# A change to a kernel

A Trainium2 kernel in Tile. Each change is traced through the code before it is run; then its result is given, and at the end why.

## The inputs

From the reference program:

~~~python
D_MODEL = 1024
BATCH = 1
SEQ = 256
DEPTH = 2
D_FF = 2816
A_GROUPS = 4
A_GROUP_DIM = 128
A_WIDTH = A_GROUPS * A_GROUP_DIM
SGU_CHUNK = 128
B_HEADS = 8
HEAD_DIM = 64
B_WIDTH = B_HEADS * HEAD_DIM
MIX_WIDTH = A_WIDTH + B_WIDTH
IN_WIDTH = 2 * A_WIDTH + 3 * B_WIDTH
DILATED_BRANCHES = ((128, 1), (512, 4), (2048, 16))
HALF_STEPS = 64
ATT_BLOCK = 64
ROPE_THETA = 10000.0
POOL_WINDOWS = (2, 4, 8, 16)
POOL_GROUP_DIM = D_MODEL // len(POOL_WINDOWS)
N_EVEN = (DEPTH + 1) // 2
N_ODD = DEPTH // 2
RMS_EPS = 1e-6
NEG_BIG = -1e30
kernel_name = 'hybrid_sgu_dilated_pool_encoder'
_drawn_inputs = setup_inputs
def setup_inputs(seed: int = 0) -> dict:
    key = jax.random.key(seed)
    ks = jax.random.split(key, 20)
    def nrm(k, shape, sc):
        return jax.random.normal(k, shape, jnp.float32) * sc
    def gain(k, shape):
        return 1.0 + 0.02 * jax.random.normal(k, shape, jnp.float32)
    return {
        'x': nrm(ks[0], (BATCH, SEQ, D_MODEL), 1.0),
        'ffn1_norm': gain(ks[1], (DEPTH, D_MODEL)),
        'ffn1_w_gate': nrm(ks[2], (DEPTH, D_MODEL, D_FF), D_MODEL ** -0.5),
        'ffn1_w_up': nrm(ks[3], (DEPTH, D_MODEL, D_FF), D_MODEL ** -0.5),
        'ffn1_w_down': nrm(ks[4], (DEPTH, D_FF, D_MODEL), D_FF ** -0.5),
        'mix_norm': gain(ks[5], (DEPTH, D_MODEL)),
        'even_w_in': nrm(ks[6], (N_EVEN, D_MODEL, IN_WIDTH), D_MODEL ** -0.5),
        'sgu_norm': gain(ks[7], (N_EVEN, A_GROUPS, A_GROUP_DIM)),
        'sgu_w_spatial': nrm(ks[8], (N_EVEN, A_GROUPS, SGU_CHUNK, SGU_CHUNK), SGU_CHUNK ** -0.5),
        'sgu_b_spatial': 1.0 + 0.1 * jax.random.normal(ks[9], (N_EVEN, A_GROUPS, SGU_CHUNK), jnp.float32),
        'attn_q_norm': gain(ks[10], (N_EVEN, HEAD_DIM)),
        'attn_k_norm': gain(ks[11], (N_EVEN, HEAD_DIM)),
        'even_w_out': nrm(ks[12], (N_EVEN, MIX_WIDTH, D_MODEL), MIX_WIDTH ** -0.5),
        'pool_w_group': nrm(ks[13], (N_ODD, len(POOL_WINDOWS), POOL_GROUP_DIM, POOL_GROUP_DIM), POOL_GROUP_DIM ** -0.5),
        'pool_scale': gain(ks[14], (N_ODD, D_MODEL)),
        'ffn2_norm': gain(ks[15], (DEPTH, D_MODEL)),
        'ffn2_w_gate': nrm(ks[16], (DEPTH, D_MODEL, D_FF), D_MODEL ** -0.5),
        'ffn2_w_up': nrm(ks[17], (DEPTH, D_MODEL, D_FF), D_MODEL ** -0.5),
        'ffn2_w_down': nrm(ks[18], (DEPTH, D_FF, D_MODEL), D_FF ** -0.5),
    }
def setup_inputs(seed=0):
    import zlib
    import numpy as np
    out = dict(_drawn_inputs(seed))
    spreads = {}
    factors = {'ffn1_norm': 4.648,
     'mix_norm': 2.925,
     'sgu_norm': 7.097,
     'attn_q_norm': 8.0,
     'attn_k_norm': 8.0,
     'pool_scale': 5.034,
     'ffn2_norm': 6.144}
    for name, (base, spread) in spreads.items():
        noise = np.random.default_rng([zlib.crc32(name.encode()), seed]).standard_normal(out[name].shape)
        drawn = base * np.exp(spread * noise) if base else spread * noise
        out[name] = __import__('jax').numpy.asarray(drawn.astype(out[name].dtype))
    for name, factor in factors.items():
        out[name] = (out[name] * factor).astype(out[name].dtype)
    return out
~~~

## The kernel

This version passes the check below.

~~~python
import math
from collections import deque
from contextlib import ExitStack
import concourse.bass as bass
import concourse.tile as tile
from concourse import mybir
from concourse._compat import with_exitstack
F32 = mybir.dt.float32
F32R = mybir.dt.float32r
AF = mybir.ActivationFunctionType
OP = mybir.AluOpType
AX = mybir.AxisListType
P = 128
D = 1024
S = 256
FF = 2816
KD = D // P
KF = FF // P
NT = S // P
HEADS = 8
HD = 64
GROUPS = 4
EPS = 1e-6
BRANCHES = ((128, 1), (512, 4), (2048, 16))
HALF_STEPS = 64
WINDOWS = (2, 4, 8, 16)
CT = 16
STEP = 4
UNIT = CT * P
RAW = 6
SPLIT = 4
WARM = 20
KM = 5
EXTRA_AT = 2 * 33 + 33 + 14 + 1
PLAN = "HHSHSHSH"
V_NORM = 0
V_POOL = 48
V_SGU = 56
V_N = 60
class Task:
    def __init__(self, eng, fn, deps=(), can=None, urgent=False):
        self.eng, self.fn, self.deps, self.can, self.urgent = eng, fn, deps, can, urgent
        self.end = None
    def expected(self):
        return self.end if self.end is not None else max((d.expected() for d in self.deps), default=0.0) + 0.8
    def ready(self):
        t = 0.0
        for d in self.deps:
            if d.end is None:
                return None
            t = max(t, d.end + (0.08 if d.eng != self.eng else 0.0))
        if self.can:
            c = self.can()
            if c is None:
                return None
            t = max(t, c)
        return t
class Order:
    def __init__(self, nc):
        self.nc = nc
        self.t = 0.0
        self.clock = {"V": 0.0, "A": 0.0, "G": 0.0, "Q": 0.0}
        self.late = {e: [] for e in self.clock}
        self.late["E"] = []
        self.stream = {e: deque() for e in self.clock}
        self.lost = []
    def task(self, eng, fn, *deps, can=None, urgent=False):
        t = Task(eng, fn, deps, can, urgent)
        self.late[eng].append(t)
        return t
    def emit(self, t, ready):
        if t.eng == "E":
            t.fn()
            t.end = self.t + 0.1
        else:
            self.clock[t.eng] = max(self.clock[t.eng], ready)
            t.fn()
            t.end = self.clock[t.eng] + (2.0 if t.eng == "Q" else 0.0)
    def emit_now(self, t):
        self.late[t.eng].remove(t)
        self.emit(t, t.ready())
    def step(self, e):
        now = self.clock[e]
        for i, t in enumerate(self.late[e]):
            r = t.ready()
            if r is not None and r <= now:
                del self.late[e][i]
                self.emit(t, r)
                return
        if self.stream[e]:
            r = self.stream[e][0].ready()
            soon = any(t.urgent and t.expected() - 0.8 < now + 1.2 for t in self.late[e])
            if r is not None and r <= now and not soon:
                self.emit(self.stream[e].popleft(), r)
                return
        self.clock[e] = now + 0.05
    def run(self):
        while True:
            e = min(self.clock, key=self.clock.get)
            if self.clock[e] < self.t:
                self.step(e)
                continue
            for i, t in enumerate(self.late["E"]):
                r = t.ready()
                if r is not None and r <= self.t:
                    del self.late["E"][i]
                    self.emit(t, r)
                    break
            else:
                return
    def wait(self, done, what):
        t = self.t
        while not done():
            self.t += 0.05
            self.run()
            assert self.t < t + 100, what
        if self.t > t:
            self.lost.append((t, self.t - t, what))
    def need(self, task, what=""):
        if task is not None:
            self.wait(lambda: task.end is not None and task.end <= self.t, what)
class Engine:
    def __init__(self, order, eng, key):
        self.order, self.eng, self.key = order, eng, key
    def __getattr__(self, name):
        f, o, key = getattr(self.eng, name), self.order, self.key
        def call(*args, **kw):
            n = max([math.prod(a.shape[1:]) for a in (*args, *kw.values()) if hasattr(a, "shape")], default=0)
            if key == "E":
                m = kw["rhs"] if "rhs" in kw else args[1]
                n = math.prod(m.shape[1:])
                if name == "transpose":
                    o.t += 0.11
                elif m.dtype == F32R:
                    o.t += max(0.12, 0.013 + n / 2.4e3)
                else:
                    o.t += max(0.11, n / 600)
            elif key == "V":
                o.clock[key] += 0.16 + n / 960
            elif key == "A":
                o.clock[key] += 0.21 + n / 1230
            elif key == "G":
                o.clock[key] += 0.4 + n / 350
            else:
                o.clock[key] += n / 760 + 0.05
            return f(*args, **kw)
        return call
class Slots:
    def __init__(self, tiles):
        self.free = [(0.0, i, t) for i, t in enumerate(tiles)]
    def can(self):
        return min(self.free)[0] if self.free else None
    def get(self):
        s = min(self.free)
        self.free.remove(s)
        return s[1:]
    def put(self, s, t):
        self.free.append((t, *s))
class Unit:
    ok = None
class Weights:
    def __init__(self, order, engines, src, raw, split):
        self.o, self.src = order, src
        self.V, self.A, self.Q = engines
        self.raw, self.split = Slots(raw), Slots(split)
    def add(self, eng, fn, *deps, can=None):
        t = Task(eng, fn, deps, can)
        self.o.stream[eng].append(t)
        return t
    def load(self, parts):
        u = Unit()
        def fn():
            u.raw = self.raw.get()
            for put, src in parts:
                self.Q.dma_start(put(u.raw[1]), src)
        u.load = self.add("Q", fn, can=self.raw.can)
        u.value = u.load
        return u
    def high(self, u, src, view):
        def fn():
            u.slot = self.split.get()
            u.h, u.l = u.slot[1]
            self.A.activation(view(u.h), view.raw(src.raw[1]), AF.Copy)
        u.hi = self.add("A", fn, src.value, can=self.split.can)
    def low(self, u, src, view, last):
        def fn():
            self.V.tensor_sub(view(u.l), view.raw(src.raw[1]), view(u.h).bitcast(F32))
            if last:
                self.raw.put(src.raw, self.o.clock["V"])
        u.ok = self.add("V", fn, u.hi)
        return u
    def sum(self, a, b, hold, last=()):
        def fn():
            x = a.raw[1]
            self.V.tensor_add(x, x, b.raw[1])
            for u in last:
                self.raw.put(u.raw, self.o.clock["V"])
        a.value = self.add("V", fn, a.value, b.value, *hold)
    def done(self, u):
        self.split.put(u.slot, self.o.t)
class Plain:
    def __call__(self, t):
        return t
    def raw(self, t):
        return t
class Rows:
    def __call__(self, t):
        return t.rearrange("p (k q n) -> p q k n", k=4, q=4)
    def raw(self, t):
        return t.rearrange("p (q k n) -> p q k n", q=4, k=4)
PLAIN, ROWS = Plain(), Rows()
class Blocks:
    def __init__(self, weights, units):
        self.W, self.units = weights, units
        self.pos = 0
        self.tasks = {}
    def at(self, step, *tasks):
        self.tasks.setdefault(step, []).extend(tasks)
    def boundary(self):
        for f in self.tasks.pop(self.pos // STEP, []):
            f()
        self.W.o.run()
    def take(self, n=1):
        if self.pos % CT == 0:
            if self.pos:
                self.W.done(self.units.popleft())
        if self.pos % STEP == 0:
            self.boundary()
        u, o = self.units[0], self.pos % CT
        if o == 0:
            self.W.o.need(u.ok, "weights")
        assert o % STEP + n <= STEP
        self.pos += n
        return u.h[:, o * P:(o + n) * P], u.l[:, o * P:(o + n) * P]
    def close(self):
        assert self.pos % CT == 0 and len(self.units) == 1
        self.W.done(self.units.popleft())
@with_exitstack
def tile_encoder(ctx: ExitStack, tc: tile.TileContext, x, w, vecs, qk_gain, w_sp, b_sp, rope, mask, pool_op, eye, out):
    nc = tc.nc
    cst = ctx.enter_context(tc.tile_pool(name="cst", bufs=1))
    tmp = ctx.enter_context(tc.tile_pool(name="tmp", bufs=2))
    tiny = ctx.enter_context(tc.tile_pool(name="tiny", bufs=4))
    t2k_pool = ctx.enter_context(tc.tile_pool(name="t2k_pool", bufs=8))
    psum_a = ctx.enter_context(tc.tile_pool(name="psum_a", bufs=4, space=bass.MemoryType.PSUM))
    psum_b = ctx.enter_context(tc.tile_pool(name="psum_b", bufs=4, space=bass.MemoryType.PSUM))
    raws = [cst.tile([P, UNIT], F32, name=f"raw{i}") for i in range(RAW)]
    splits = [tuple(cst.tile([P, UNIT], F32R, name=f"w{p}{i}") for p in "hl") for i in range(SPLIT)]
    xh = cst.tile([P, KD, S], F32R, name="xh")
    xl = cst.tile([P, KD, S], F32R, name="xl")
    xg = cst.tile([P, KD, S], F32, name="xg")
    shared = ctx.enter_context(tc.tile_pool(name="shared", bufs=1))
    ctx.enter_context(tc.manual_schedule())
    O = Order(nc)
    V, A, G = Engine(O, nc.vector, "V"), Engine(O, nc.scalar, "A"), Engine(O, nc.gpsimd, "G")
    E, Q = Engine(O, nc.tensor, "E"), Engine(O, nc.sync, "Q")
    W = Weights(O, (V, A, Q), w, raws, splits)
    task, need = O.task, O.need
    def f32(ap):
        return ap.bitcast(F32)
    def t2k(a, b):
        return t2k_pool.tile([P, a, b], F32, name="t2k")
    def bank():
        return psum_a.tile([P, 512], F32, name="bank")
    def bank2():
        return psum_b.tile([P, 512], F32, name="bank2")
    def gate_up(c0, f0, half, gu):
        a = (2 * half + gu) * 512
        return W.load([(lambda t: t.rearrange("p (f n) -> p f n", f=4),
                        w[c0 + f0:c0 + f0 + 4, :, a:a + 512].rearrange("f p n -> p f n"))])
    def gate_and_up(c0, f0, half):
        parts = []
        for f in range(2):
            src = w[c0 + f0 + f, :, half * 1024:half * 1024 + 1024].rearrange("p (g n) -> p g n", g=2)
            parts.append((lambda t, f=f: t.rearrange("p (g f n) -> p g f n", g=2, f=2)[:, :, f], src))
        return W.load(parts)
    def down_blocks(c0, f0, n, d0, dn):
        parts = []
        for d in range(dn):
            s = (d0 + d) * KF + f0
            done = 0
            while done < n:
                c, b = divmod(s + done, CT)
                m = min(n - done, CT - b)
                o = (d * n + done) * P
                parts.append((lambda t, o=o, m=m: t[:, o:o + m * P], w[c0 + KF + c, :, b * P:(b + m) * P]))
                done += m
        return W.load(parts)
    def plain(u, view=PLAIN):
        W.high(u, u, view)
        return W.low(u, u, view, True)
    def derived(src):
        u = Unit()
        W.high(u, src, ROWS)
        return u
    def ffn_stream(c0, first):
        f, before, f0 = [], [], 0
        for j, kind in enumerate(PLAN):
            u = {"f0": f0}
            f.append(u)
            if kind == "H":
                u["rows"] = [plain(gate_and_up(c0, f0, half), ROWS) if j or not first else Unit() for half in range(2)]
                if j + 1 < len(PLAN):
                    u["down"] = [b() for b in before]
            else:
                b11, b12 = gate_up(c0, f0, 0, 0), gate_up(c0, f0, 0, 1)
                b21, b22 = gate_up(c0, f0, 1, 0), gate_up(c0, f0, 1, 1)
                u["b11"], u["b21"], u["b22"] = b11, b21, b22
                W.high(b11, b11, ROWS)
                W.low(b11, b11, ROWS, False)
                W.sum(b11, b12, (b11.hi, b11.ok))
                W.high(b21, b21, ROWS)
                W.low(b21, b21, ROWS, False)
                t1 = u["t1"] = derived(b11)
                W.low(t1, b11, ROWS, False)
                W.sum(b11, b22, (t1.hi, t1.ok))
                t2 = u["t2"] = derived(b11)
                W.sum(b12, b22, ())
                W.low(t2, b11, ROWS, False)
                W.high(b22, b22, ROWS)
                W.low(b22, b22, ROWS, True)
                W.sum(b11, b21, (t2.hi, t2.ok), last=(b21,))
                t3 = u["t3"] = derived(b12)
                W.low(t3, b12, ROWS, True)
                down = [before[0]()]
                t4 = u["t4"] = derived(b11)
                W.low(t4, b11, ROWS, True)
                u["down"] = down + [b() for b in before[1:]]
            n = 2 if kind == "H" else 4
            later = [lambda d0=d0, n=n, f0=f0: plain(down_blocks(c0, f0, n, d0, CT // n)) for d0 in range(0, KD, CT // n)]
            if j + 1 < len(PLAN):
                before = later
            f0 += n
        f.append([b() for b in before + later])
        return f
    def chunk_stream(c0, n):
        return deque(plain(W.load([(lambda t: t, w[c]) ])) for c in range(c0, c0 + n))
    vec = cst.tile([P, V_N], F32, name="vec")
    X = cst.tile([P, KD, S], F32, name="X")
    ident = cst.tile([P, P], F32, name="ident")
    maskn = cst.tile([P, NT, S], F32, name="maskn")
    acc = cst.tile([P, 2, S], F32, name="acc")
    for_tables = {}
    wsp = cst.tile([P, GROUPS, P], F32, name="wsp")
    bsp = cst.tile([P, GROUPS, P], F32, name="bsp")
    units = [ffn_stream(0, True), chunk_stream(33, 14), ffn_stream(47, False), ffn_stream(80, False),
             chunk_stream(113, 1), ffn_stream(114, False)]
    def first_pieces(units):
        pieces = {}
        def load(q, half, k0, k1):
            u = units[half]
            if k0 == 0:
                u.raw, u.pieces = W.raw.get(), {}
            rows = u.raw[1].rearrange("p (g f k n) -> p g f k n", g=2, f=2, k=4)
            for f in range(2):
                src = w[f, :, 1024 * half:1024 * half + 1024].rearrange("p (g k n) -> p g k n", g=2, k=4)
                q.dma_start(rows[:, :, f, k0:k1], src[:, :, k0:k1])
        def split(half, k0, k1, *deps):
            u = units[half]
            k = slice(k0, k1)
            def high():
                if k0 == 0:
                    u.slot = W.split.get()
                    u.h, u.l = u.slot[1]
                A.activation(ROWS(u.h)[:, :, k], ROWS.raw(u.raw[1])[:, :, k], AF.Copy)
            def low():
                V.tensor_sub(ROWS(u.l)[:, :, k], ROWS.raw(u.raw[1])[:, :, k], f32(ROWS(u.h)[:, :, k]))
                if k1 == 4:
                    W.raw.put(u.raw, O.clock["V"])
            u.ok = task("V", low, task("A", high, *deps))
            for i in range(k0, k1):
                u.pieces[i] = u.ok
        def now(fn):
            t = task("Q", fn)
            O.emit_now(t)
            return t
        n = Norm(0)
        weights = {}
        now(lambda: Q.dma_start(vec, vecs))
        for i in range(4):
            half, k0, k1 = ((0, 0, 1), (0, 1, 4), (1, 0, 2), (1, 2, 4))[i]
            a = now(lambda: Q.dma_start(X[:, 2 * i:2 * i + 2], x[:, 2 * i:2 * i + 2]))
            b = now(lambda: load(nc.scalar if half == 0 else Q, half, k0, k1))
            n.first_pair(i, a)
            split(half, k0, k1, b)
        now(lambda: Q.dma_start(ident, eye))
        for i in range(4):
            n.first_gain(i, n.ok[i])
            n.square(i, n.ok[i])
        return n
    ones = cst.tile([P, 1], F32, name="ones")
    nc.gpsimd.memset(ones, 1.0)
    warm = tmp.tile([P, S], F32R, name="sq")
    zero = tmp.tile([P, S], F32, name="sq")
    nc.vector.memset(zero, 0.0)
    nc.scalar.activation(warm, zero, AF.Copy)
    ps = bank2()
    for _ in range(WARM):
        nc.tensor.matmul(ps[:, :S], lhsT=warm[:, :P], rhs=warm, start=True, stop=True)
    mhalf = cst.tile([P, 16], F32, name="mhalf")
    nc.gpsimd.memset(mhalf, -0.5)
    tab = cst.tile([P, 2, 2, NT, HD], F32, name="tab")
    def mixer_loads():
        Q.dma_start(maskn, mask)
        trig = for_tables["trig"] = tmp.tile([P, 2, NT, HD], F32, name="sq")
        gain = for_tables["gain"] = tmp.tile([P, 2, HD], F32, name="sq")
        Q.dma_start(trig, rope)
        Q.dma_start(gain, bass.AP(tensor=qk_gain.tensor, offset=qk_gain.offset, ap=[[0, P], [HD, 2], [1, HD]]))
        Q.dma_start(wsp, w_sp)
        Q.dma_start(bsp, bass.AP(tensor=b_sp.tensor, offset=b_sp.offset, ap=[[0, P], [P, GROUPS], [1, P]]))
    def rope_tables():
        h = HD // 2
        trig, gain = for_tables["trig"], for_tables["gain"]
        for j, f in ((0, -1.0), (1, 8.0)):
            g = gain[:, j, :]
            for t in range(NT):
                for what, dst, src in ((0, slice(0, HD), slice(0, HD)), (1, slice(0, h), slice(h, HD)),
                                       (1, slice(h, HD), slice(0, h))):
                    V.scalar_tensor_tensor(tab[:, j, what, t, dst], trig[:, what, t, dst], f, g[:, src],
                                           op0=OP.mult, op1=OP.mult)
    class Norm:
        def __init__(self, index):
            self.g = V_NORM + KD * index
            self.h, self.l = xh, xl
            self.acc = acc
            self.ok, self.gained, self.summed = [], [], []
        def pair(self, i, *deps):
            p = slice(2 * i, 2 * i + 2)
            def gain_by():
                for k in (2 * i, 2 * i + 1):
                    A.activation(xg[:, k], X[:, k], AF.Copy, scale=vec[:, self.g + k:self.g + k + 1])
            a = task("A", gain_by, *deps, urgent=True)
            self.gained.append(a)
            h = task("A", lambda: A.activation(self.h[:, p], xg[:, p], AF.Copy), a, urgent=True)
            self.ok.append(task("V", lambda: V.tensor_sub(self.l[:, p], xg[:, p], f32(self.h[:, p])), h, urgent=True))
            self.square(i, a)
        def first_pair(self, i, *deps):
            k2 = (2 * i, 2 * i + 1)
            def high():
                for k in k2:
                    A.activation(self.h[:, k], X[:, k], AF.Copy, scale=vec[:, self.g + k:self.g + k + 1])
            def low():
                for k in k2:
                    V.scalar_tensor_tensor(self.l[:, k], X[:, k], vec[:, self.g + k:self.g + k + 1], f32(self.h[:, k]),
                                           op0=OP.mult, op1=OP.subtract)
            self.ok.append(task("V", low, task("A", high, *deps)))
        def first_gain(self, i, *deps):
            def gain_by():
                for k in (2 * i, 2 * i + 1):
                    A.activation(xg[:, k], X[:, k], AF.Copy, scale=vec[:, self.g + k:self.g + k + 1])
            self.gained.append(task("A", gain_by, *deps))
        def square(self, i, *deps):
            sq = []
            def square():
                sq.append(self.acc if i == 0 else tmp.tile([P, 2, S], F32, name="sq"))
                A.activation(sq[0], X[:, 2 * i:2 * i + 2], AF.Square)
            t = task("A", square, *deps)
            if i in (1, 2):
                t = task("V", lambda: V.tensor_add(self.acc, self.acc, sq[0]), t)
            self.summed.append(t)
            if i == 3:
                self.last = sq
        def sums(self, ps):
            for t in range(NT):
                for j, a in enumerate((self.acc, self.acc, self.last[0], self.last[0])):
                    E.matmul(ps[:, t:t + 1], lhsT=a[:, j % 2, t * P:(t + 1) * P], rhs=ones, start=j == 0, stop=j == 3)
        def mean(self, ps):
            self.v = tmp.tile([P, NT], F32, name="v")
            V.tensor_scalar(self.v, ps[:, :NT], 1.0 / D, EPS, op0=OP.mult, op1=OP.add)
        def columns(self):
            for t in self.summed:
                need(t, "squares")
            ps = bank2()
            self.sums(ps)
            self.mean(ps)
            self.col = rsqrt(self.v, NT)()
        def columns_soon(self, ring):
            s = {}
            def sums():
                s[0] = ring.get()
                self.sums(s[0][1])
            def mean():
                self.mean(s[0][1])
                ring.put(s[0], O.clock["V"])
            def root():
                s[1] = rsqrt(self.v, NT)
            def refine():
                self.col = s[1]()
                self.half = tmp.tile([P, 2, NT], F32, name="half")
                for i, f in enumerate((0.5, -0.5)):
                    V.tensor_scalar(self.half[:, i], self.col, f, None, op0=OP.mult)
            a = task("E", sums, *self.summed, can=ring.can)
            b = task("V", mean, a)
            self.cols = task("V", refine, task("G", root, b))
        def rows(self):
            ps = bank2()
            for t in range(NT):
                E.matmul(ps[:, t * P:(t + 1) * P], lhsT=self.col[:, t:t + 1].to_broadcast([P, P]), rhs=ident,
                         start=True, stop=True)
            self.row = tmp.tile([P, 2, S], F32, name="sq")[:, 0]
            A.activation(self.row, ps[:, :S], AF.Copy)
        def combine(self):
            a11, a12 = xg[:, :4, :P], xg[:, 4:, :P]
            a21, a22 = xg[:, :4, P:], xg[:, 4:, P:]
            made = []
            combos = self.sums_of_x = shared.tile([P, 8, 4, P], F32R, name="combos")
            def add(make, *deps):
                i = len(made)
                s = []
                def fn():
                    s.append(t2k(4, P))
                    make(s[0])
                v = task("V", fn, *deps, *self.gained)
                h = task("A", lambda: A.activation(combos[:, 2 * i], s[0], AF.Copy), v)
                l = task("V", lambda: V.tensor_sub(combos[:, 2 * i + 1], s[0], f32(combos[:, 2 * i])), h)
                made.append(l)
                return s, v
            s1, v1 = add(lambda s: V.tensor_sub(s, a22, a21))
            s2, v2 = add(lambda s: V.scalar_tensor_tensor(s, s1[0], -1.0, a11, op0=OP.mult, op1=OP.subtract), v1)
            add(lambda s: V.tensor_sub(s, a11, a21))
            add(lambda s: V.scalar_tensor_tensor(s, s2[0], -1.0, a12, op0=OP.mult, op1=OP.subtract), v2)
            self.combos = made
    def rsqrt(v, n):
        y = tmp.tile([P, n], F32, name="rs_y")
        G.tensor_tensor(y, v, mhalf[:, :n], op=OP.pow)
        def refine():
            a = tmp.tile([P, n], F32, name="rs_a")
            V.scalar_tensor_tensor(a, y, -0.5, y, op0=OP.mult, op1=OP.mult)
            V.tensor_mul(a, a, v)
            r = tmp.tile([P, n], F32, name="rs_r")
            V.scalar_tensor_tensor(r, a, 1.5, y, op0=OP.add, op1=OP.mult)
            return r
        return refine
    def mm3(ps, wh, wl, xh, xl, first, last):
        E.matmul(ps, lhsT=wh, rhs=xh, start=first, stop=False)
        E.matmul(ps, lhsT=wh, rhs=xl, start=False, stop=False)
        E.matmul(ps, lhsT=wl, rhs=xh, start=False, stop=last)
        O.run()
    def mm3x(ps, xh, xl, wh, wl, first, last, more=False):
        E.matmul(ps, lhsT=xh, rhs=wh, start=first, stop=False, skip_group_check=more)
        E.matmul(ps, lhsT=xh, rhs=wl, start=False, stop=False, skip_group_check=more)
        E.matmul(ps, lhsT=xl, rhs=wh, start=False, stop=last, skip_group_check=more)
        O.run()
    def ffn(n, f, nxt, store=False, soon=(), after_last_sums=None):
        accs = [bank() for _ in range(4)]
        ring = Slots([bank2() for _ in range(4)])
        def ring_get():
            O.wait(lambda: ring.free, "a bank")
            return ring.get()
        n.columns_soon(ring)
        yb = shared.tile([P, 2, 2, 4, S], F32R, name="yb")
        tok = [slice(t * P, (t + 1) * P) for t in range(NT)]
        def rows(u, k):
            c = slice(k * 512, (k + 1) * 512)
            return u.h[:, c], u.l[:, c]
        def act(src, t, *deps, free=None):
            g = []
            def fn():
                g.append(t2k(1, src().shape[1])[:, 0])
                A.activation(g[0], src(), AF.Silu, scale=n.col[:, t:t + 1])
                if free:
                    ring.put(free(), O.clock["A"])
            return g, task("A", fn, n.cols, *deps)
        def gated(g, src, t, sign, *deps, free=None):
            def fn():
                V.scalar_tensor_tensor(g[0], src(), n.half[:, sign, t:t + 1], g[0], op0=OP.mult, op1=OP.mult)
                if free:
                    ring.put(free(), O.clock["V"])
            return task("V", fn, *deps)
        def turned(buf, ys):
            s = {}
            def turn():
                s[0] = ring.get()
                for i, (y, c, _, _, _) in enumerate(ys):
                    E.transpose(s[0][1][:, i * P:(i + 1) * P], y[0][:, c:c + P], ident)
            def part(h):
                if len({t for _, _, _, _, t in ys}) == 1:
                    return yb[:, buf, h, :, tok[ys[0][4]]], s[0][1].rearrange("p (k s) -> p k s", k=4)
                return yb[:, buf, h, :2], s[0][1].rearrange("p (k s) -> p k s", k=2)
            def high():
                a, b = part(0)
                A.activation(a, b, AF.Copy)
            def low():
                (h, b), (l, _) = part(0), part(1)
                V.tensor_sub(l, b, f32(h))
                ring.put(s[0], O.clock["V"])
            a = task("E", turn, *[d for _, _, d, _, _ in ys], can=ring.can)
            return task("V", low, task("A", high, a))
        def whole(buf, g, t, d):
            return turned(buf, [(g, k * P, d, k, t) for k in range(4)])
        started = [False] * 4
        def down(part, u, d0, dn, d1=0, dn1=KD, last=None):
            buf, ys, nf = part
            need(u.ok, "down weights")
            for y in ys:
                need(y, "y")
            for d in range(d0, d0 + dn):
                o = d % 2 * S
                ps = accs[d // 2]
                for k in range(nf):
                    c = ((d - d1) * nf + k) * P
                    first = not started[d // 2]
                    started[d // 2] = True
                    mm3(ps[:, o:o + S], u.h[:, c:c + P], u.l[:, c:c + P], yb[:, buf, 0, k], yb[:, buf, 1, k], first,
                        last is not None and o > 0 and k == nf - 1)
                if last and o:
                    last(d // 2)
            if d + 1 == d1 + CT // nf:
                W.done(u)
        def downs(i):
            if prev and i < len(u["down"]):
                dn = CT // prev[2]
                down(prev, u["down"][i], i * dn, dn, i * dn)
        def product(ps, a, b, first=False, more=False):
            need(b.ok, "weights")
            for k in range(4):
                mm3x(ps[1], a[0][:, k], a[1][:, k], *rows(b, k), first and k == 0, k == 3, more)
            W.done(b)
        def x_part(half, t):
            return [p[:, 4 * half:4 * half + 4, tok[t]] for p in (n.h, n.l)]
        def plain_chunk(u, buf):
            ps = [ring_get() for _ in range(NT)]
            for k in range(KD):
                b = u["rows"][k // 4]
                need(n.ok[k // 2], "x")
                need(b.pieces[k % 4] if hasattr(b, "pieces") else b.ok, "weights")
                for t in range(NT):
                    mm3x(ps[t][1], n.h[:, k, tok[t]], n.l[:, k, tok[t]], *rows(b, k % 4), k == 0, k == KD - 1)
                if k % 4 == 3:
                    W.done(b)
            ys = []
            for t in range(NT):
                g, a = act(lambda t=t: ps[t][1][:, :2 * P], t)
                ys.append((g, gated(g, lambda t=t: ps[t][1][:, 2 * P:], t, 0, a, free=lambda t=t: ps[t])))
            return [turned(buf, [(ys[t][0], k * P, ys[t][1], k, t) for k in range(2) for t in range(NT)])]
        def seven(u, buf):
            def combo(i):
                need(n.combos[i], "sums of x")
                return n.sums_of_x[:, 2 * i], n.sums_of_x[:, 2 * i + 1]
            def keep(ps, *deps):
                s = []
                def fn():
                    s.append(t2k(1, 512)[:, 0])
                    A.activation(s[0], ps[1], AF.Copy)
                return s, task("A", fn, *deps)
            def add(s, ps, dep, free=True):
                def fn():
                    V.tensor_add(s[0], s[0], ps[1])
                    if free:
                        ring.put(ps, O.clock["V"])
                return task("V", fn, dep)
            pa, pc, pb = ring_get(), ring_get(), ring_get()
            product(pa, x_part(0, 0), u["b11"], True)
            base, got1 = keep(pa)
            product(pc, combo(0), u["t1"], True)
            q5, got5 = keep(pc)
            product(pb, x_part(1, 0), u["b21"], True)
            g0, a0 = act(lambda: base[0], 0, add(base, pb, got1))
            need(got1, "the copied bank")
            product(pa, combo(1), u["t2"], False, True)
            u2, got2 = keep(pa)
            need(got5, "the copied bank")
            product(pc, combo(3), u["b22"], False, True)
            c12 = add(u2, pc, got2)
            made = [whole(buf, g0, 0, gated(g0, lambda: u2[0], 0, 1, a0, c12))]
            need(got2, "the copied bank")
            product(pa, combo(2), u["t3"], False, True)
            c22 = add(q5, pa, got5, False)
            downs(0)
            need(c22, "the read bank")
            product(pa, x_part(1, 1), u["t4"], False, True)
            g1, a1 = act(lambda: pa[1], 1, free=lambda: pa)
            made.append(whole(buf, g1, 1, gated(g1, lambda: q5[0], 1, 1, a1, c22)))
            downs(1)
            return made
        prev = None
        for j, kind in enumerate(PLAN):
            u, buf = f[j], j % 2
            if kind == "H":
                made = plain_chunk(u, buf)
                if j == 0:
                    n.combine()
                    for fn in soon:
                        fn()
                if j + 1 < len(PLAN):
                    downs(0)
                    downs(1)
            else:
                made = seven(u, buf)
            prev, older = (buf, made, 2 if kind == "H" else 4), prev
            if after_last_sums and "S" not in PLAN[j + 1:]:
                after_last_sums()
                after_last_sums = None
        m = Norm(nxt) if nxt is not None else None
        stored = []
        def finish(i):
            p = slice(2 * i, 2 * i + 2)
            t = task("V", lambda: V.tensor_add(X[:, p], X[:, p], accs[i].rearrange("p (d s) -> p d s", d=2)), urgent=True)
            if m:
                m.pair(i, t)
            if store:
                stored.append(task("Q", lambda: Q.dma_start(out[:, p], X[:, p]), t))
        n0 = CT // older[2]
        for i in range(5):
            if i < 4:
                d = 2 * i
                down(older, f[-1][d // n0], d, 2, d // n0 * n0)
            if i:
                down(prev, f[-1][-1], 2 * i - 2, 2, last=finish)
        for t in stored:
            need(t)
        return m
    def natural(n, B):
        ps = [bank() for _ in range(NT)]
        for k in range(KD):
            need(n.ok[k // 2], "x")
            wh, wl = B.take(4)
            for t in range(NT):
                s = slice(t * P, (t + 1) * P)
                mm3x(ps[t], n.h[:, k, s], n.l[:, k, s], wh, wl, k == 0, k == KD - 1)
        return ps
    def even_mixer(n, units, nxt):
        B = Blocks(W, units)
        arena = shared.tile([P, 4096], F32, name="combos")
        cat = shared.tile([P, 2, KD, S], F32R, name="yb")
        ch, cl = cat[:, 0], cat[:, 1]
        used = [0]
        def keep(*shape):
            size = math.prod(shape)
            a = arena[:, used[0]:used[0] + size]
            used[0] += size
            return a.rearrange("p (a b) -> p a b", a=shape[0]) if len(shape) == 2 else a
        qT, kT = keep(4, S), keep(4, S)
        vv = [keep(512) for _ in range(NT)]
        gv = [keep(512) for _ in range(NT)]
        u = xg[:, :GROUPS]
        def at(step, *tasks):
            B.at(step, *tasks)
        def gated(ps, step):
            ss = tmp.tile([P, NT, GROUPS], F32, name="ss")
            sq, r = {}, {}
            def act_t(t):
                A.activation(gv[t], ps[t], AF.Gelu, scale=n.col[:, t:t + 1])
                sq[t] = t2k(GROUPS, P)
                A.activation(sq[t].rearrange("p g d -> p (g d)"), gv[t], AF.Square)
            def sum_t(t):
                V.tensor_reduce(ss[:, t, :], sq[t], op=OP.add, axis=AX.X)
            def root():
                v = tmp.tile([P, NT * GROUPS], F32, name="ssv")
                V.tensor_scalar(v, ss.rearrange("p t g -> p (t g)"), 1.0 / P, EPS, op0=OP.mult, op1=OP.add)
                r[0] = rsqrt(v, NT * GROUPS)
            def refine():
                r[0] = r[0]().rearrange("p (t g) -> p t g", t=NT)
            def mul_t(t):
                g3 = gv[t].rearrange("p (g d) -> p g d", g=GROUPS)
                V.tensor_mul(g3, g3, r[0][:, t, :, None].to_broadcast([P, GROUPS, P]))
            at(step, lambda: act_t(0))
            at(step + 1, lambda: act_t(1), lambda: sum_t(0))
            at(step + 2, lambda: sum_t(1))
            at(step + 3, root)
            at(step + 5, refine, lambda: mul_t(0))
            at(step + 6, lambda: mul_t(1))
        def prepare(ps, j, dst, step):
            ss = tmp.tile([P, NT, HEADS], F32, name="ss")
            z, sq, m, r, pt = {}, {}, {}, {}, {}
            h = HD // 2
            def act_t(t):
                z[t] = t2k(HEADS, HD)
                A.activation(z[t].rearrange("p h d -> p (h d)"), ps[t], AF.Copy, scale=n.col[:, t:t + 1])
                sq[t] = t2k(HEADS, HD)
                A.activation(sq[t].rearrange("p h d -> p (h d)"), ps[t], AF.Square, scale=n.col[:, t:t + 1])
            def sum_t(t):
                V.tensor_reduce(ss[:, t, :], sq[t], op=OP.add, axis=AX.X)
                m[t] = t2k(HEADS, HD)
                for a, b in ((slice(0, h), slice(h, HD)), (slice(h, HD), slice(0, h))):
                    G.tensor_tensor(m[t][:, :, a], z[t][:, :, b],
                                            tab[:, j, 1, t, None, a].to_broadcast([P, HEADS, h]), op=OP.mult)
            def cos_t(t):
                V.tensor_mul(z[t], z[t], tab[:, j, 0, t, None, :].to_broadcast([P, HEADS, HD]))
            def add_t(t):
                V.tensor_add(z[t], z[t], m[t])
            def root():
                v = tmp.tile([P, NT * HEADS], F32, name="ssv")
                V.tensor_scalar(v, ss.rearrange("p t h -> p (t h)"), 1.0, HD * EPS, op0=OP.mult, op1=OP.add)
                r[0] = rsqrt(v, NT * HEADS)
            def refine():
                r[0] = r[0]().rearrange("p (t h) -> p t h", t=NT)
            def mul_t(t):
                V.tensor_mul(z[t], z[t], r[0][:, t, :, None].to_broadcast([P, HEADS, HD]))
            def turn(t):
                b = bank2()
                for i in range(4):
                    E.transpose(b[:, i * P:(i + 1) * P],
                                        z[t][:, 2 * i:2 * i + 2, :].rearrange("p h d -> p (h d)"), ident)
                A.activation(dst[:, :, t * P:(t + 1) * P], b.rearrange("p (i s) -> p i s", i=4), AF.Copy)
            at(step, lambda: act_t(0))
            at(step + 1, lambda: act_t(1), lambda: sum_t(0))
            at(step + 2, lambda: sum_t(1))
            at(step + 3, root, lambda: cos_t(0))
            at(step + 4, lambda: add_t(0))
            at(step + 5, lambda: cos_t(1))
            at(step + 6, lambda: add_t(1))
            at(step + 7, refine, lambda: mul_t(0))
            at(step + 8, lambda: mul_t(1))
            at(step + 10, lambda: turn(0), lambda: turn(1))
        def spatial(g, step):
            a = {}
            def mix():
                ps = bank2()
                for t in range(NT):
                    E.matmul(ps[:, t * P:(t + 1) * P], lhsT=gv[t][:, g * P:(g + 1) * P], rhs=wsp[:, g, :],
                                     start=True, stop=True)
                m = t2k(NT, P)
                V.scalar_tensor_tensor(m, ps[:, :S].rearrange("p (t s) -> p t s", t=NT),
                                               vec[:, V_SGU + g:V_SGU + g + 1],
                                               bsp[:, g, None, :].to_broadcast([P, NT, P]), op0=OP.mult, op1=OP.add)
                a[0] = t2k(1, S)[:, 0]
                V.tensor_mul(a[0], u[:, g], m.rearrange("p t s -> p (t s)"))
                A.activation(ch[:, g], a[0], AF.Copy)
            at(step, mix)
            at(step + 1, lambda: V.tensor_sub(cl[:, g], a[0], f32(ch[:, g])))
        def pair(i, step):
            halves = (slice(0, HD), slice(HD, P))
            p, st, pt = {}, {}, {}
            def scores():
                ps = [bank() for _ in halves]
                for t in range(NT):
                    for j, b in enumerate(halves):
                        E.matmul(ps[j][:, t * S:(t + 1) * S], lhsT=qT[b, i, t * P:(t + 1) * P],
                                         rhs=kT[b, i, :], start=True, stop=True)
                for j in range(2):
                    st[j] = tiny.tile([P, 3, NT], F32, name="st")
                    p[j] = t2k(NT, S)
                    for t in range(NT):
                        V.tensor_tensor_reduce(out=p[j][:, t], in0=ps[j][:, t * S:(t + 1) * S], in1=maskn[:, t],
                                                       scale=1.0, scalar=3e38, op0=OP.add, op1=OP.min,
                                                       accum_out=st[j][:, 0, t:t + 1])
                        A.activation(p[j][:, t], p[j][:, t], AF.Exp, scale=-1.0, bias=st[j][:, 0, t:t + 1],
                                             accum_out=st[j][:, 1, t:t + 1])
            def scale(j):
                V.reciprocal(st[j][:, 2], st[j][:, 1])
                for t in range(NT):
                    V.tensor_scalar(p[j][:, t], p[j][:, t], st[j][:, 2, t:t + 1], None, op0=OP.mult)
            def turn(j):
                pt[j] = t2k(NT, S)
                ps = bank()
                for c in range(NT):
                    for t in range(NT):
                        o = c * S + t * P
                        E.transpose(ps[:, o:o + P], p[j][:, t, c * P:(c + 1) * P], ident)
                A.activation(pt[j].rearrange("p c s -> p (c s)"), ps, AF.Copy)
            def output():
                ps = bank()
                for c in range(NT):
                    for j, b in enumerate(halves):
                        h = 2 * i + j
                        E.matmul(ps[b, :S], lhsT=vv[c][:, h * HD:(h + 1) * HD], rhs=pt[j][:, c, :],
                                         start=c == 0, stop=c == NT - 1)
                k = GROUPS + i
                A.activation(ch[:, k], ps[:, :S], AF.Copy)
                V.tensor_sub(cl[:, k], ps[:, :S], f32(ch[:, k]))
            at(step, scores)
            at(step + 1, lambda: scale(0), lambda: scale(1))
            at(step + 2, lambda: turn(0))
            at(step + 3, lambda: turn(1))
            at(step + 4, output)
        at(8, n.columns)
        at(13, n.rows)
        prepare(natural(n, B), 1, kT, 9)
        prepare(natural(n, B), 0, qT, 16)
        gated(natural(n, B), 24)
        for g in range(GROUPS):
            ps = bank2()
            for k in range(KD):
                wh, wl = B.take()
                mm3(ps[:, :S], wh, wl, n.h[:, k], n.l[:, k], k == 0, k == KD - 1)
            def gate(g=g, ps=ps):
                t = t2k(1, S)[:, 0]
                V.tensor_mul(t, ps[:, :S], n.row)
                A.activation(u[:, g], t, AF.Gelu)
            at(26 + 2 * g, gate)
        for g in range(GROUPS):
            spatial(g, 33 + 2 * g)
        one = tmp.tile([P, 1], F32, name="one")
        at(36, lambda: A.activation(one, ones, AF.Exp))
        psv = []
        for t in range(NT):
            at(40, lambda t=t: A.activation(vv[t], psv[t], AF.Copy, scale=n.col[:, t:t + 1]))
        for i in range(HEADS // 2):
            pair(i, 39 + 2 * i)
        psv += natural(n, B)
        m = Norm(nxt)
        B.boundary()
        ps = [bank2() for _ in range(KD // 2)]
        for k in range(KM):
            for d in range(KD):
                wh, wl = B.take()
                o = d % 2 * S
                mm3(ps[d // 2][:, o:o + S], wh, wl, ch[:, k], cl[:, k], k == 0 and o == 0, False)
        for i in range(KD // 2):
            for d in (2 * i, 2 * i + 1):
                o = d % 2 * S
                for k in range(KM, KD):
                    wh, wl = B.take()
                    mm3(ps[i][:, o:o + S], wh, wl, ch[:, k], cl[:, k], False, k == KD - 1 and o > 0)
            def add(i=i):
                p = slice(2 * i, 2 * i + 2)
                V.tensor_add(X[:, p], X[:, p], ps[i].rearrange("p (d s) -> p d s", d=2))
            m.pair(i, task("V", add, urgent=True))
        B.close()
        return m
    def odd_mixer(n, units, nxt):
        B = Blocks(W, units)
        hw = shared.tile([P, NT, D], F32, name="yb")
        banks = []
        for g in range(4):
            ps = bank()
            if g == 3:
                n.columns()
            need(n.ok[g], "x")
            wh, wl = B.take(4)
            for t in range(NT):
                for k in range(2):
                    kk, s, c = 2 * g + k, slice(t * P, (t + 1) * P), slice(k * 256, (k + 1) * 256)
                    mm3x(ps[:, t * 256:(t + 1) * 256], n.h[:, kk, s], n.l[:, kk, s], wh[:, c], wl[:, c], k == 0, k == 1)
            banks.append(ps)
        B.close()
        for g in range(4):
            c = slice(g * 256, (g + 1) * 256)
            A.activation(hw[:, 0, c], banks[g][:, :256], AF.Copy, scale=n.col[:, 0:1])
            V.tensor_scalar(hw[:, 1, c], banks[g][:, 256:], n.col[:, 1:2], None, op0=OP.mult)
        m = Norm(nxt)
        op = extra[0].rearrange("p (t g s) -> p t g s", t=NT, g=4)
        first = P - max(WINDOWS) // 2
        for i in range(KD // 2):
            ps = bank2()
            for e in (2 * i, 2 * i + 1):
                c, o = slice(e * P, (e + 1) * P), e % 2 * S
                E.matmul(ps[:, o:o + S], lhsT=hw[:, 0, c], rhs=op[:, 0, e // 2, :], start=o == 0, stop=False)
                E.matmul(ps[:, o + first:o + S], lhsT=hw[:, 1, c], rhs=op[:, 1, e // 2, first:], start=False,
                         stop=o > 0)
                O.run()
            def add(i=i, ps=ps):
                for e in (2 * i, 2 * i + 1):
                    o = e % 2 * S
                    V.scalar_tensor_tensor(X[:, e], ps[:, o:o + S], vec[:, V_POOL + e:V_POOL + e + 1], X[:, e],
                                           op0=OP.mult, op1=OP.add)
            m.pair(i, task("V", add, urgent=True))
        return m
    extra = []
    def load_pool():
        extra.append(shared.tile([P, UNIT], F32, name="combos"))
        Q.dma_start(extra[0], pool_op)
    n = first_pieces(units[0][0]["rows"])
    n = ffn(n, units[0], 1, soon=[lambda: task("V", rope_tables, task("Q", mixer_loads))])
    n = even_mixer(n, units[1], 2)
    n = ffn(n, units[2], 3)
    n = ffn(n, units[3], 4, after_last_sums=lambda: task("Q", load_pool))
    n = odd_mixer(n, units[4], 5)
    ffn(n, units[5], None, store=True)
_OUT = "out_dram"
def _constants():
    import numpy as np
    inv = (np.float32(10000.0) ** (-np.arange(0, HD, 2, dtype=np.float32) / np.float32(HD))).astype(np.float32)
    ang = np.arange(S, dtype=np.float32)[:, None] * inv[None, :]
    ang = np.concatenate([ang, ang], axis=-1)
    sin = np.sin(ang).astype(np.float32)
    sin[:, :HD // 2] *= -1
    rope = np.stack([np.cos(ang).astype(np.float32), sin])
    rope = rope.reshape(2, NT, P, HD).transpose(2, 0, 1, 3)
    i = np.arange(S)
    rel = i[None, :] - i[:, None]
    count = sum(((rel % dil == 0) & (abs(rel) <= HALF_STEPS * dil)).astype(np.int64) for _, dil in BRANCHES)
    mask = np.where(count > 0, -np.log(np.maximum(count, 1)), 1e30).astype(np.float32)
    mask = mask.reshape(NT, P, S).transpose(1, 0, 2)
    pool = np.zeros((4, S, S))
    for g, win in enumerate(WINDOWS):
        lo = win // 2
        start, end = np.clip(i - lo, 0, S), np.clip(i - lo + win, 0, S)
        inside = (i[:, None] >= start[None, :]) & (i[:, None] < end[None, :])
        pool[g] = inside / (end - start)[None, :] - np.eye(S)
    pool = pool.astype(np.float32).reshape(4, NT, P, S).transpose(2, 1, 0, 3).reshape(P, CT * P)
    return rope, mask, pool, np.eye(P, dtype=np.float32)
def kernel(**inputs):
    import numpy as np
    import concourse.bacc as bacc
    from concourse.bass_utils import run_bass_kernel_spmd
    a = {k: np.asarray(v) for k, v in inputs.items()}
    def stationary(m, cols=P):
        k, n = m.shape
        return m.reshape(k // P, P, n // cols, cols).transpose(2, 1, 0, 3)
    def chunks(m):
        return m.reshape(P, -1, CT * P).transpose(1, 0, 2)
    def flat(m):
        return chunks(m.transpose(1, 0, 2, 3).reshape(P, -1))
    rope, mask, pool, eye = _constants()
    def ffn(pre, layer):
        g, u = stationary(a[pre + "_w_gate"][layer]), stationary(a[pre + "_w_up"][layer])
        h = np.stack([g.reshape(KF, P, 2, 4 * P), u.reshape(KF, P, 2, 4 * P)], axis=3)
        yield h.reshape(KF, P, CT * P)
        yield flat(stationary(a[pre + "_w_down"][layer]))
    w_in, w_out = a["even_w_in"][0], a["even_w_out"][0]
    zu, zv, zq, zk, za = (w_in[:, 512 * i:512 * (i + 1)] for i in range(5))
    parts = [*ffn("ffn1", 0)]
    parts += [flat(stationary(z, 512)) for z in (zk, zq, zv)]
    parts += [flat(stationary(zu)), flat(stationary(za, 512))]
    wo = stationary(w_out)
    parts += [chunks(np.concatenate([wo[:, :, :KM].transpose(1, 2, 0, 3).reshape(P, -1),
                                     wo[:, :, KM:].transpose(1, 0, 2, 3).reshape(P, -1)], axis=1))]
    parts += [*ffn("ffn2", 0), *ffn("ffn1", 1)]
    wg = np.stack([stationary(a["pool_w_group"][0, g], 256)[0] for g in range(4)])
    parts += [flat(wg)]
    parts += [*ffn("ffn2", 1)]
    w = np.concatenate(parts)
    assert sum(len(p) for p in parts[:-2]) == EXTRA_AT
    norms = [a[k][i] for k, i in (("ffn1_norm", 0), ("mix_norm", 0), ("ffn2_norm", 0),
                                  ("ffn1_norm", 1), ("mix_norm", 1), ("ffn2_norm", 1))]
    vecs = np.concatenate([np.concatenate(norms).reshape(-1, P), a["pool_scale"][0].reshape(-1, P),
                           a["sgu_norm"][0]]).T
    arrays = {
        "x_in": a["x"][0].T.reshape(KD, P, S).transpose(1, 0, 2),
        "w_in": w,
        "vecs_in": vecs,
        "qk_gain_in": np.concatenate([a["attn_q_norm"], a["attn_k_norm"]]),
        "w_sp_in": a["sgu_w_spatial"][0].transpose(2, 0, 1),
        "b_sp_in": a["sgu_b_spatial"][0],
        "rope_in": rope,
        "mask_in": mask,
        "pool_in": pool,
        "eye_in": eye,
    }
    arrays = {k: np.ascontiguousarray(v) for k, v in arrays.items()}
    nc = bacc.Bacc("TRN2", target_bir_lowering=False, num_devices=1)
    args = [nc.dram_tensor(k, v.shape, F32, kind="ExternalInput").ap() for k, v in arrays.items()]
    args.append(nc.dram_tensor(_OUT, (P, KD, S), F32, kind="ExternalOutput").ap())
    with tile.TileContext(nc) as tc:
        tile_encoder(tc, *args)
    r = run_bass_kernel_spmd(nc, [arrays], core_ids=[0])
    o = np.asarray(r.results[0][_OUT])
    return np.ascontiguousarray(o.transpose(2, 1, 0).reshape(1, S, D))
~~~

## The check

Each version is built for the chip and then run in the instruction-level simulator with its race detector on. The run must end, and the outputs must be finite and agree with the reference within bounds. A version can fail by a data race, a semaphore race, a deadlock, NaN or inf, wrong values, a read of memory that it has not written, or a refusal by the build. The simulator fills memory that was never written with NaN and refuses most reads of bytes that still belong to an earlier tile. Tile gives a tile its slot at its first write; tiles of one tag take their slots in the order in which the code first writes them, while other ready work may be reordered; a deadlock over slots is found when the kernel is built.

## Change 1, to the kernel above

~~~diff
--- before.py
+++ after.py
@@ -384,9 +384,6 @@
             n.first_pair(i, a)
             split(half, k0, k1, b)
         now(lambda: Q.dma_start(ident, eye))
-        for i in range(4):
-            n.first_gain(i, n.ok[i])
-            n.square(i, n.ok[i])
         return n
     ones = cst.tile([P, 1], F32, name="ones")
     nc.gpsimd.memset(ones, 1.0)
@@ -475,9 +472,8 @@
             self.mean(ps)
             self.col = rsqrt(self.v, NT)()
         def columns_soon(self, ring):
-            s = {}
+            s = {0: ring.get()}
             def sums():
-                s[0] = ring.get()
                 self.sums(s[0][1])
             def mean():
                 self.mean(s[0][1])
@@ -489,7 +485,7 @@
                 self.half = tmp.tile([P, 2, NT], F32, name="half")
                 for i, f in enumerate((0.5, -0.5)):
                     V.tensor_scalar(self.half[:, i], self.col, f, None, op0=OP.mult)
-            a = task("E", sums, *self.summed, can=ring.can)
+            a = task("E", sums, *self.summed)
             b = task("V", mean, a)
             self.cols = task("V", refine, task("G", root, b))
         def rows(self):
@@ -547,7 +543,8 @@
         def ring_get():
             O.wait(lambda: ring.free, "a bank")
             return ring.get()
-        n.columns_soon(ring)
+        if n.summed:
+            n.columns_soon(ring)
         yb = shared.tile([P, 2, 2, 4, S], F32R, name="yb")
         tok = [slice(t * P, (t + 1) * P) for t in range(NT)]
         def rows(u, k):
@@ -628,6 +625,12 @@
                     mm3x(ps[t][1], n.h[:, k, tok[t]], n.l[:, k, tok[t]], *rows(b, k % 4), k == 0, k == KD - 1)
                 if k % 4 == 3:
                     W.done(b)
+            if not n.summed:
+                for i in range(4):
+                    n.square(i, n.ok[i])
+                n.columns_soon(ring)
+                for i in range(4):
+                    n.first_gain(i, n.ok[i])
             ys = []
             for t in range(NT):
                 g, a = act(lambda t=t: ps[t][1][:, :2 * P], t)
~~~

### Trace

**Step 1. The hunks.**
- Hunk 1 removes from `first_pieces` the eight calls `first_gain(i)` and `square(i)`. They write `xg`, `acc` and three tiles of tag `sq` (pool `tmp`, bufs=2).
- Hunks 2 and 3 make `columns_soon` take its `bank2` slot when called, and drop `can=ring.can`.
- Hunk 4 calls `columns_soon` at ffn start only if `n.summed` is non-empty.
- Hunk 5 creates squares, columns and gains after the matmul loop of the first `plain_chunk`, when `summed` is empty.

**Step 2. Are the names set before use?** `act` evaluates `n.cols` when it is called, which follows `n.columns_soon(ring)`. `n.combine()` expands `*self.gained` after `plain_chunk` returns, when the list has four entries. `need(n.ok[k // 2])` still finds the `first_pair` tasks. For j=1 `n.summed` has four entries, so the block is skipped. `acc` is written by `square(0)` before the two adds. Nothing is read unwritten.

**Step 3. Does the ring run dry?** In the first ffn, `ps` takes slots 0 and 1, columns take 2, and 3 remains. Chunk 1 takes 3 and then waits in `ring_get`. Slots 0 and 1 return in `gated`, and 2 returns in `mean`. In the Python model none of these needs a further slot. In later ffns slot 0 is held until `mean` and the chunk takes 1 and 2; the squares were already created by `pair`. Four tiles sit in four PSUM slots, and the first write of tile 0 merely comes after those of 1 and 2. The ring closes.

**Step 4. PSUM groups and operands.** `sums` writes two one-column groups in its own bank, one after the other. The bank differs from those of `ps`, so no open accumulation is cleared. The instructions and operands are the old ones, hence legal. `first_gain` writes `xg` before the combos that read it, and it reads `X`, which is not changed until `finish`.

**Step 5. Who else uses tag `sq`?** `mixer_loads` allocates `trig` and `gain` under name `sq` in `tmp`. Both are released only after `rope_tables` on V. That Q task has no dependency and is created by `soon` right after `plain_chunk`, with no `O.run` between it and the new square tasks. Formerly the squares had been tasked long before. The question is whether `mixer_loads` can be emitted before `sq` of `square(3)`. The model clocks decide this.

**Step 6. Clocks up to the end of chunk 0.**
- Q: `vec` 0.13, the X pairs 0.72 each, the half-1 pieces 1.45 each, `ident` 0.22. This gives 6.14.
- A: pair and split highs alternate from 2.95 and end near 10.5.
- V: pair 0 low ends at 4.7, split 0 at 5.4, pair 1 at 6.3, split 1 at 8.55, pair 2 at 9.4, split 2 at 10.6, pair 3 at 11.5, split 3 at 12.7.
- E: k=0 starts at about 5.45. Each k costs 6 × 0.226 = 1.36. k=1 waits for split 1, until 8.55. Seven more k end at about 18.1.

**Step 7. Q and A at 18.1.** The Q stream loads rows0 (2.79, clock 8.93), rows1 (11.73), the down unit in eight parts of 0.387 (14.82), b11 (2.745, 17.57), then b12, since the raws of the first pieces are free. Q stands at 20.31. The A stream takes rows0 at about 11.0 and rows1 at 13.8. The down unit, whose load ends at 16.82, starts at about 16.95 and leaves A at about 18.83.

**Step 8. Emission order.** Each square costs 512/1230 + 0.21 = 0.63. `square(0)` is emitted at 18.83, `square(1)` at 19.45, `square(2)` at 20.08 and `square(3)` at 20.71. `run` picks the smallest clock, and Q at 20.31 comes before 20.71. Late tasks go before the stream, so `mixer_loads` is emitted between `square(2)` and `square(3)`. The first writes of tag `sq` are then sq1, sq2, trig, gain, sq3. The margin is about 0.4 in the model. An earlier Q would give the same kind of order; only a Q clock later by 0.4 would avoid it.

**Step 9. Does that order close a cycle?** With two slots, trig takes sq1's after the add of sq1, and gain takes sq2's after the add of sq2. sq3 needs trig's or gain's slot, and both wait for the `rope_tables` instructions on V. The Q loads cost 2.78, so `mixer_loads` ends at 23.09 + 2.0, and `rope_tables` is ready at about 25.17. `sums` depends on `square(3)` and is emitted on E at about 21.4. `mean` follows on V at about 21.5, or after one stream piece, still before 25.17. So V's order has `mean` before `rope_tables`. `mean` waits for `sums`, `sums` waits for sq3's write, that write waits for trig's release, and the release waits for `rope_tables`, behind `mean` on V. The circle is closed if V keeps the emitted order.

**Step 10. Is that order kept?** `ctx.enter_context(tc.manual_schedule())` together with the whole `Order` model indicates that emitted order is engine order, though the builder's code is not shown. A also queues the gains and weight highs behind `square(3)`, so V's later stream work would stall too.

**Step 11. Races or values.** The semaphores are generated from the accesses. The arithmetic of squares, gains and columns is unchanged, so no race or wrong value appears.

**Step 12. Weighing.** The foremost risk is the two-slot tag `sq`, shared by the delayed squares and the long-lived `trig` and `gain`. The hand timing places `mixer_loads` before the last square, which gives a slot cycle found at build. The narrow margin leaves some chance of a pass. The forecast is a deadlock.

Verdict before the run: it deadlocks (chance of passing: 30 in 100).

### Result

The version deadlocked.

~~~text
DeadlockException: Deadlock detected!
Tile sq_260 (needed by I-261, InstActivation from kernel.py::146) is waiting for a slot of tag 'sq' (without tag= or offset=, a tile's tag is its name) of pool 'tmp' (bufs=2); all of that tag's slots are held by sq_254, sq_255.
If the tiles on a line above must be live at the same time, raise bufs= for their tag or give some of them another tag.
  line 1039, in kernel: with tile.TileContext(nc) as tc:
~~~

## Trying a fix

Steps 8 and 9 found this fault. By the numbering, sq_254 and sq_255 are likely `trig` and `gain`, and sq_260 the square written after them by I-261. `mixer_loads`, still without a dependency, must follow `n.cols`, hence the squares and `sums`.

~~~diff
--- before.py
+++ after.py
@@ -956,5 +956,5 @@
         Q.dma_start(extra[0], pool_op)
     n = first_pieces(units[0][0]["rows"])
-    n = ffn(n, units[0], 1, soon=[lambda: task("V", rope_tables, task("Q", mixer_loads))])
+    n = ffn(n, units[0], 1, soon=[lambda: task("V", rope_tables, task("Q", mixer_loads, n.cols))])
     n = even_mixer(n, units[1], 2)
     n = ffn(n, units[2], 3)
~~~

When `soon` runs, `n` is still the first `Norm` and `n.cols` exists. That task follows all squares, both adds, `sums` and `mean`, so `trig` and `gain` take slots whose last readers are already emitted and do not wait for `rope_tables`. The tables come later, but their first use is in the even mixer. What remains is that shifted emission may expose a cycle over `t2k` or the weight buffers; none appears in the code, so a pass is likely. Chance of passing: 86 in 100.

The patched version passed the check.

The run confirms that the build now orders the kernel and that the outputs agree with the reference; the patched version was not run on a chip. The patch cures the fault and keeps every hunk of the change. It places the mixer's loads later in the emitted order than the slots need: `n.cols` also covers `mean`, `root` and `refine`, where by the code `sums` would do; that lesser dependency was not run.

## Why change 1 failed

The rule is that of the two slots of tag `sq` in pool `tmp`: a third tile waits for the last use of an earlier one, and that use must not lie behind an instruction that needs the third tile. The limit comes from `bufs=2`, and Tile gives a slot at the first write. In the passing kernel `first_pieces` tasked the squares before `soon` ran, which kept them ahead of `mixer_loads`.

On a chip. The build stops while the instructions are being ordered, so no program exists and nothing reaches a chip.

The trace in hindsight. Steps 5, 8 and 9 decided it, and their findings hold: the shared tag, the emission of `mixer_loads` ahead of a square, and the closed circle. The times that step 9 gives for `sums` and `mean` are too early, however. `sums` also depends on the two adds on V, which follow the down unit's `low` there and end at about 22.6, and its eight matmuls cost 0.88. By the same model `sums` is emitted at about 22.7 and `mean` at about 23.8, which is still before 25.17. The message does not print which square was waiting; number 3 is the trace's own finding. Step 10 rested on builder code that is not shown, for whether `manual_schedule` keeps the emitted order; the deadlock supports it. Step 12's doubt about the margin is settled against a pass. The ring of banks closed in step 3 is unchanged in the patched version, whose pass bears that step out.

To carry over. When a change delays tasks that allocate from a small shared tag, list every long-lived tile of that tag, and check by the kernel's own emission clocks whether those tiles are now written first and whether their release lies behind an instruction that needs the delayed one.
